# Transformer layer: feed-forward, sparse attention with gated convolution, second feed-forward

A Trainium2 kernel in Tile, and a series of changes to it. Each change is traced through the code, then its result is given.

The kernel streams weights through a ring of raw buffers: `load` issues the transfers, and `split` turns each unit into a high and a low F32R part on ScalarE and VectorE for TensorE to multiply. Work on finished results is queued by unit number with `later` and `early`, and `next` runs whatever is due before it hands out more weight blocks. From the gates on, some pairs of block rows are multiplied by a scheme that needs sums of weight blocks: "S" pairs form them on the fly, while for "P" pairs `prepare` forms them early and stores them in DRAM scratch tiles named `sums{i}`. The feed-forward, the mixer and the second feed-forward share this one stream. Pools with tags reuse SBUF and PSUM slots, and the framework's dependency tracking orders a slot's next writer after its last reader.

## The inputs

The reference program's inputs, by name, type and shape:

~~~text
x: float32 [1, 256, 2048]
meta_tokens: float32 [16, 2048]
ffn1_norm_g: float32 [1, 2048]
ffn1_w_gate: float32 [1, 2048, 5632]
ffn1_w_up: float32 [1, 2048, 5632]
ffn1_w_down: float32 [1, 5632, 2048]
mix_norm_g: float32 [1, 2048]
w_in: float32 [1, 2048, 9808]
q_norm_g: float32 [1, 128]
k_norm_g: float32 [1, 128]
conv_w: float32 [1, 3, 1024]
conv_b: float32 [1, 1024]
w_attn_branch: float32 [1, 1024, 2048]
w_conv_branch: float32 [1, 1024, 2048]
w_out: float32 [1, 2048, 2048]
ffn2_norm_g: float32 [1, 2048]
ffn2_w_gate: float32 [1, 2048, 5632]
ffn2_w_up: float32 [1, 2048, 5632]
ffn2_w_down: float32 [1, 5632, 2048]
~~~

## The kernel

This version passes the check below. Parts that the changes do not touch are left out, as marked.

~~~python
from contextlib import ExitStack
import numpy as np
import concourse.bass as bass
import concourse.tile as tile
from concourse import mybir
from concourse._compat import with_exitstack
F32 = mybir.dt.float32
F32R = mybir.dt.float32r
AF = mybir.ActivationFunctionType
ALU = mybir.AluOpType
AX = mybir.AxisListType
P = 128
D = 2048
KD = D // P
FF = 5632
NF = FF // P
FHALF = NF // 2
SEQ = 256
META = 16
T = META + SEQ
H = 8
G = 2
HD = 128
HI = 16
DI = 64
CW = 1024
KC = CW // P
TOPK = 64
EPS = 1e-6
THETA = 500000.0
NEG = -3.0e38
GONE = -3.4e38
GONE_CUT = -3.2e38
SCALE = HD ** -0.5
TT = [(0, META), (META, P), (META + P, P)]
SEEN = [META, META + P, T]
NKW = DI + HI
SMALL = 3 * KD + 3 * KC + KC + 2 * HD
ROPE = 2 * 16 + 2 * 8
MM_BUFS = 4
SLOTS = 6
SPLIT_BUFS = 4
AHEAD = 3
NT = SEQ // P
WIDE = 512
NG = FF // WIDE
PAIRS = KD // 2
KINDS = "PPCPPPCC"
ORDER = [3, 5, 0, 7, 1, 6, 2, 4]
PARTS = [range(0, 4), range(4, 8), range(8, NG)]
PLAN = [step for gs in PARTS for step in [("up", g) for g in gs] + [("down", gs)]]
SEVEN = (3, 5, 7, 1)
SUMS = ((1, 1, 0), (0, 0, 2), (2, 2, 1), (3, 3, 2))
SEVEN2 = (3, 5, 7, 1, 6)
LATE = (8, 4)
SIDE = 6
def pairs_up(g):
    return list(zip("CCCPCPCC", range(PAIRS)) if g == 0 else zip(KINDS, ORDER))
def pairs_gate(c):
    return list(zip("CCCSCSCC", range(PAIRS)) if c == 0 else zip("CSSCSSCC", [0, 3, 5, 2, 7, 1, 4, 6]))
def pairs_down(gs, half):
    a = list(gs)
    if len(a) > 3:
        kinds, at = [
            ("CCPPCPPC", [(0, 2), (1, 2), (0, 0), (1, 0), (2, 2), (2, 0), (3, 0), (3, 2)]),
            ("CPPCPPCC", [(0, 2), (0, 0), (1, 0), (1, 2), (2, 0), (3, 0), (2, 2), (3, 2)]),
        ][half]
    else:
        kinds, at = [
            ("CCPCPC", [(0, 2), (1, 2), (0, 0), (2, 0), (1, 0), (2, 2)]),
            ("CPCPCC", [(0, 2), (0, 0), (1, 2), (1, 0), (2, 0), (2, 2)]),
        ][half]
    return [(k, a[i], f) for k, (i, f) in zip(kinds, at)]
LINE = 64
PITCH = 5 * LINE
LATER = LINE - META
SUB = 1024
RAW = 2048
class Stream:
    def __init__(self, nc, raw, split_pool):
        self.nc = nc
        self.ring = [(raw, i) for i in range(2 * SLOTS)]
        self.owner, self.pos = {}, 0
        self.split_pools, self.ahead, self.n_tiles = [split_pool], AHEAD, 0
        self.loads, self.subs = [], []
        self.raw, self.ready, self.sums, self.extra = {}, {}, {}, None
        self.n_loaded = self.n_split = self.at = 0
        self.blocks, self.waiting, self.steps = [], [], []
        self.first = []
        self.ahead_of, self.prep = [], []
    def add(self, src, n, width, whole=True):
        per = min(SUB // width, SUB // P)
        for k in range(0, n, per):
            m = min(per, n - k)
            if not whole or k % (2 * per) == 0:
                c = 0
                end = min(n, k + (2 * per if whole else m))
                self.loads.append((src[:, k * width : end * width], (end - k) * width))
            self.subs.append((len(self.loads) - 1, "raw", c, m, width))
            c += m * width
    def add_pair(self, kind, four, ahead):
# ... lines 102 to 104 left out
        if kind == "P":
            src, made = ahead.pop(0)
            self.ahead_of.append((src, made))
            self.add(made, 4, WIDE, False)
            self.add(src[:, WIDE:], 3, WIDE, False)
            return
        g, n = len(self.loads), len(self.subs)
        self.add(ahead.pop(0), 4, WIDE, False)
        self.subs[n:] = [(g, "sums", 0, 2, WIDE), (g, "raw", 0, 2, WIDE), (g + 1, "raw", 0, 2, WIDE), (g + 1, "sums", 2 * WIDE, 1, WIDE)]
        def add(*abc):
            def block(i):
                x = self.extra if i < 3 else self.raw[g + (i - 3) // 2]
                i = i if i < 3 else (i - 3) % 2
                return x[:, i * WIDE : (i + 1) * WIDE]
            def fn():
                self.load(g + 2)
                for to, a, b in abc:
                    self.nc.vector.tensor_add(block(to), block(a), block(b))
            return fn
        self.sums.update({n: add((0, 3, 4), (1, 3, 5)), n + 1: add((3, 1, 4)), n + 2: add((2, 3, 6))})
    def widen(self, raw, split_pool):
        self.ring += [(raw, i) for i in range(6)]
        self.split_pools, self.ahead = [split_pool] + self.split_pools * 2, AHEAD + 2
        self.n_tiles = 0
    def prepare(self, tile_of, n, depth, u0, u1):
        nc = self.nc
        todo = self.ahead_of[:n]
        del self.ahead_of[:n]
        tiles = {}
        def fetch(i):
            if i < len(todo):
                tiles[i] = tile_of(i)
                nc.gpsimd.dma_start(tiles[i], todo[i][0])
        def add(i, out, a, b):
            x = [tiles[i][:, j * WIDE : (j + 1) * WIDE] for j in range(4)]
            nc.vector.tensor_add(x[out], x[a], x[b])
        def store(i):
            nc.gpsimd.dma_start(todo[i][1], tiles.pop(i))
            fetch(i + depth)
        fns = []
        for i in range(len(todo)):
            for out, a, b in SUMS:
                fns.append(lambda i=i, out=out, a=a, b=b: add(i, out, a, b))
            fns[-1] = lambda i=i, fn=fns[-1]: (fn(), store(i))
        first = (u0, lambda: [fetch(i) for i in range(depth)])
        at = [u0 + 4 + n * (u1 - u0 - 4) // len(fns) for n in range(len(fns))]
        if depth == 1:
            at = [u0 + 5 + n // 4 * (u1 - u0) // n_pairs + n % 4 for n_pairs in [len(todo)] for n in range(len(fns))]
        self.prep = [first] + list(zip(at, fns))
    def load(self, upto):
        split = self.subs[self.n_split][0] if self.n_split < len(self.subs) else len(self.loads)
        while self.n_loaded < min(upto, len(self.loads)):
            src, n = self.loads[self.n_loaded]
            m = -(-n // WIDE)
            at = self.pos
            while at + m > len(self.ring) or self.ring[at + m - 1][0] is not self.ring[at][0]:
                at = (at + 1) % len(self.ring)
            slots = self.ring[at : at + m]
            if any(self.owner.get((id(t), i), -1) >= split for t, i in slots):
                return
            for t, i in slots:
                self.owner[id(t), i] = self.n_loaded
            self.pos = (at + m) % len(self.ring)
            t, i = slots[0]
            self.raw[self.n_loaded] = raw = t[:, i * WIDE : i * WIDE + n]
            self.nc.sync.dma_start(raw, src)
            self.n_loaded += 1
    def sum_ahead(self):
        for n in (self.n_split, self.n_split + 1):
            if n in self.sums and self.extra is not None:
                self.sums.pop(n)()
    def split(self, upto):
        nc = self.nc
        while self.n_split < min(upto, len(self.subs)):
# ... lines 179 to 181 left out
            g, kind, c, kk, width = self.subs[self.n_split]
            self.load(len(self.loads))
            n = kk * width
            raw = (self.extra if kind == "sums" else self.raw[g])[:, c : c + n]
            pool = self.split_pools[self.n_tiles % len(self.split_pools)]
            self.n_tiles += 1
            hi = pool.tile([P, SUB], F32R, name="whi")
            lo = pool.tile([P, SUB], F32R, name="wlo")
            to = [x[:, :n] for x in (hi, lo)]
            nc.scalar.activation(to[0], raw, AF.Copy)
            nc.vector.tensor_sub(to[1], raw, to[0].bitcast(F32))
            self.ready[self.n_split] = [
                (hi[:, i * width : (i + 1) * width], lo[:, i * width : (i + 1) * width]) for i in range(kk)
            ]
            self.n_split += 1
            self.load(len(self.loads))
    def later(self, fn, lag=1, least=0):
        self.waiting.append((max(self.at + lag - 1, least), fn))
    def early(self, fn, lag=1, least=0):
        self.first.append((max(self.at + lag - 1, least), fn))
    def run(self, queue, upto):
        due = sorted((w for w in queue if w[0] <= upto), key=lambda w: w[0])
        queue[:] = [w for w in queue if w[0] > upto]
        for _, fn in due:
            fn()
    def next(self):
        if not self.blocks:
            self.run(self.first, self.at)
            if self.steps:
                self.steps.pop(0)()
            self.split(self.at + 1 + self.ahead)
            self.run(self.waiting, self.at)
            while self.prep and self.prep[0][0] <= self.at:
                self.prep.pop(0)[1]()
            self.blocks = self.ready.pop(self.at)
            self.at += 1
        return self.blocks.pop(0)
    def some(self, most):
        out = [self.next()]
        while self.blocks and len(out) < most:
            out.append(self.blocks.pop(0))
        return out
    def rest(self):
        out, self.blocks = self.blocks, []
        return out
    def flush(self):
        while self.first or self.waiting:
            at = min(w[0] for w in self.first + self.waiting)
            self.run(self.first, at)
            self.run(self.waiting, at)
@with_exitstack
# ... lines 233 to 255 left out
):
    nc = tc.nc
    const = ctx.enter_context(tc.tile_pool(name="const", bufs=1))
    raw_pool = ctx.enter_context(tc.tile_pool(name="rawp", bufs=1))
    split_pool = ctx.enter_context(tc.tile_pool(name="splitp", bufs=SPLIT_BUFS))
    hold = ExitStack()
    hp = hold.enter_context(tc.tile_pool(name="hp", bufs=1, side="right"))
    tmp = hold.enter_context(tc.tile_pool(name="tmp", bufs=2, side="right"))
    before = ExitStack()
    psum = before.enter_context(tc.tile_pool(name="psum", bufs=MM_BUFS, space=bass.MemoryType.PSUM))
    ctx.enter_context(tc.manual_schedule())
    st = Stream(nc, raw_pool.tile([P, SLOTS * SUB], F32, name="raw"), split_pool)
    def chunks(src, i0, i1, width=P):
        for i in range(i0, i1):
            st.add(src[i], RAW // width, width)
    def ffn_chunks(wgu, wd, skip=0):
        for c in range(2):
            chunks(wgu, max(skip, c * 2 * FHALF), (c + 1) * 2 * FHALF)
            chunks(wd, c * FHALF, (c + 1) * FHALF)
    for a, b in ((0, 512), (512, 1024), (1024, RAW)):
        st.add(wgu1[0, :, a:b], (b - a) // P, P)
    ffn_chunks(wgu1, wd1, 1)
    units1 = len(st.subs)
    chunks(wk, 0, G)
    st.add(wkw, KD, NKW)
    chunks(wv, 0, G)
    chunks(wqi, 0, 8, 512)
    chunks(wq, 0, 8, 512)
    units2 = len(st.subs)
    chunks(wcv, 0, 3 * KC)
    wg_c, wg_s, w2_c, w2_p = ([w[i] for i in range(w.shape[0])] for w in (wg, wgs, w2, w2p))
    scratch = ctx.enter_context(tc.tile_pool(name="scratch", bufs=1, space=bass.MemoryType.DRAM))
    w2_p = [(w, scratch.tile([P, RAW], F32, name=f"sums{i}")) for i, w in enumerate(w2_p)]
    for c in range(D // WIDE):
        for kind, _ in pairs_gate(c):
            st.add_pair(kind, wg_c, wg_s)
        for i in range(KC // 2):
            st.add(wb[c * KC // 2 + i], 4, WIDE, False)
    for a, b in ((0, 12), (12, KD)):
        for d in range(SIDE):
# ... lines 296 to 300 left out
    const.tile([P, 32], F32, name="lead")
    h = hp.tile([P, KD, T], F32, name="h")
    flat = const.tile([P, KD * 2 * PITCH], F32R, name="act")
    act = flat.rearrange("p (k i t) -> p k i t", i=2, t=PITCH)
    ssq = [hp.tile([P, T], F32, name=f"ssq{i}") for i in range(2)]
    R = hp.tile([P, T], F32, name="R")
    rcol = const.tile([P, 6], F32, name="rcol")
    small = const.tile([P, SMALL], F32, name="small")
    ident = const.tile([P, P], F32, name="ident")
    ones = const.tile([P, P], F32, name="ones")
    r2 = const.tile([P, 2 * NT], F32, name="r2")
    const.tile([P, 32], F32, name="fill")
    tmp.tile([P, 48], F32, name="fill", bufs=1)
# ... lines 314 to 316 left out
    def load_h(k0, k1):
        nc.sync.dma_start(h[:, k0:k1, :], h_in[:, k0:k1, :])
# ... lines 319 to 323 left out
    def tables():
        nc.gpsimd.dma_start(ident, ident_in)
# ... lines 326 to 332 left out
    def mm_tile(name="mm"):
        return psum.tile([P, 512], F32, name=name, tag="mm")
    def aux_tile(name="aux"):
        return psum.tile([P, 2, 512], F32, name=name, tag="aux", bufs=2)
    def mac(ps, whi, wlo, xhi, xlo, first, last):
        nc.tensor.matmul(ps, whi, xhi, start=first, stop=False)
        nc.tensor.matmul(ps, whi, xlo, start=False, stop=False)
        nc.tensor.matmul(ps, wlo, xhi, start=False, stop=last)
    def fmajor(ps, xhi, xlo, n):
        for k in range(n):
            whi, wlo = st.next()
            mac(ps, whi, wlo, xhi(k), xlo(k), k == 0, k == n - 1)
# ... lines 345 to 352 left out
    def joined(out, ps):
        u = tmp.tile([P, T], F32, name="u", tag="sq")[:, :SEQ]
        nc.scalar.activation(u, ps[:, SEQ:], AF.Copy)
        nc.vector.tensor_add(out, ps[:, :SEQ], u)
    def add_to(x, ps, scale, pairs):
        n = x.shape[1]
        if pairs:
            u = tmp.tile([P, T], F32, name="u", tag="sq")[:, :SEQ]
            nc.scalar.activation(u, ps[:, SEQ:], AF.Copy, scale=scale)
        nc.vector.scalar_tensor_tensor(x, ps[:, :n], scale, x, op0=ALU.mult, op1=ALU.add)
        if pairs:
            nc.vector.tensor_add(x, x, u)
    def split_into(hi, lo, src):
        nc.scalar.activation(hi, src, AF.Copy)
        nc.vector.tensor_sub(lo, src, hi.bitcast(F32))
    def parts(at):
        return (lambda k, c0=0, c1=T: act[:, k, 0, at + c0 : at + c1]), (
            lambda k, c0=0, c1=T: act[:, k, 1, at + c0 : at + c1]
        )
    def next_act(d, gain, c0, at):
        x = h[:, d, c0:]
        g = gain[:, d : d + 1]
        hi, lo = (f(d, c0) for f in parts(at))
        nc.scalar.activation(hi, x, AF.Copy, scale=g)
        nc.vector.scalar_tensor_tensor(lo, x, g, hi.bitcast(F32), op0=ALU.mult, op1=ALU.subtract)
    def square(d, c0, act=True):
        x = h[:, d, c0:]
        to = ssq[d % 2][:, c0:]
        sq = to if d < 2 else tmp.tile([P, T], F32, name="sq")[:, c0:]
# ... lines 382 to 388 left out
    def rsqrt(dst, src, shape, scale):
        n, m = shape
        v, y, z = (tmp.tile([P, T], F32, name=f"rs_{i}", bufs=1)[:n, :m] for i in "vyz")
        def root():
            nc.vector.tensor_scalar(v, src, scale, EPS, op0=ALU.mult, op1=ALU.add)
            nc.scalar.activation(z, v, AF.Sqrt)
        def inverse():
            nc.vector.reciprocal(y, z)
            nc.vector.tensor_mul(z, y, y)
            nc.vector.tensor_mul(z, z, v)
            nc.vector.tensor_scalar(z, z, -0.5, 1.5, op0=ALU.mult, op1=ALU.add)
            nc.vector.tensor_mul(dst, y, z)
# ... lines 401 to 404 left out
        def total():
            nc.vector.tensor_add(ssq[0][:, c0:], ssq[0][:, c0:], ssq[1][:, c0:])
# ... lines 407 to 415 left out
        def inverse():
            box[0][1]()
            if columns:
                nc.vector.tensor_mul(wide2[0], R, R)
                for fn in rsqrt(rcol, ps[:, 1, :6], (P, 6), 1.0 / D):
                    fn()
# ... lines 422 to 434 left out
    def ffn(c0, at, done, wait):
        n = T - c0
        a_hi, a_lo = parts(at)
        with tc.tile_pool(name=f"ffn{c0}", bufs=2, reuse_waits="tile") as fp:
            mid = fp.tile([P, FHALF, 2, PITCH], F32R, name="mid", bufs=1)
            i_hi, i_lo = (mid[:, :, i, PITCH - n :] for i in range(2))
            st.prepare(
                lambda i: fp.tile([P, RAW], F32, name="prep", tag="prep", bufs=3),
# ... lines 443 to 445 left out
            def gate(pg, box):
                box["t"] = fp.tile([P, n], F32, name="t")
                nc.vector.tensor_mul(box["t"], pg[:, :n], R[:, c0:])
            def silu(box):
                box["s"] = fp.tile([P, n], F32, name="s")
                nc.scalar.activation(box["s"], box["t"], AF.Silu)
            def times(pu, box):
                box["v"] = fp.tile([P, n], F32, name="v")
                nc.vector.tensor_mul(box["v"], pu[:, :n], R[:, c0:])
                nc.vector.tensor_mul(box["v"], box["v"], box["s"])
# ... lines 456 to 498 left out
    def done1(d):
        st.later(lambda: (next_act(d, gains[1], 0, LATER), square(d, 0)), 2)
    ffn(0, LATER, done1, 10)
    banks, room = [], []
    def bank(tag, name):
        return banks[0].tile([P, WIDE], F32, name=name, tag=tag)
# ... lines 505 to 511 left out
    def both(x):
        return x[:, 0, :], x[:, 1, :]
    def four_of(src, ka, kb):
        return [both(src[:, k, :, j * P : (j + 1) * P]) for k in (ka, kb) for j in range(NT)]
    def plain_half(b11, b12, b21, b22, c1, c2, apart=False):
        if apart:
            w = [st.next(), st.next()]
# ... lines 519 to 528 left out
    def small_tile(name):
        return room[0].tile([P, WIDE], F32, name=f"v{name}", tag=f"v{name}")
    def sums_into(t, x):
        t = t.rearrange("p (f t) -> p f t", f=4)
        nc.vector.tensor_sub(t[:, :2, :], x[:, 0, :].rearrange("p (j t) -> p j t", j=NT), x[:, :, P:])
        nc.vector.tensor_add(t[:, 2, :], x[:, 1, P:], t[:, 0, :])
        nc.vector.tensor_sub(t[:, 3, :], x[:, 1, :P], t[:, 2, :])
# ... lines 536 to 538 left out
        def scaled(j):
            d = 2 * i + j
            nc.scalar.activation(x[:, j, :], h[:, d, META:], AF.Copy, scale=gain[:, d : d + 1])
# ... lines 542 to 544 left out
    def turn_four(to, m, tags, extra=None):
        for j in range(NT):
            ps = bank(tags[j], "pt")
            for f in range(4):
                nc.tensor.transpose(ps[:, f * P : (f + 1) * P], m[j][:, f * P : (f + 1) * P], ident)
            def after(j=j, ps=ps):
                cols = slice(j * P, (j + 1) * P)
                src = ps.rearrange("p (f t) -> p f t", f=4)
                if extra:
                    extra(src, cols)
                for a, b, x in to:
                    split_into(x[:, :, 0, cols], x[:, :, 1, cols], src[:, a:b, :])
            st.later(after)
# ... lines 558 to 563 left out
        def of(tag):
            if tag not in q:
                q[tag] = [bank(tag, tag), 0, {"q2": ns + 2 * nc_, "q3": ns + 2 * nc_, "q4": ns + 2 * nc_, "q8": 2 * nc_}.get(tag, ns)]
            return q[tag]
# ... lines 568 to 604 left out
    with ExitStack() as mix:
        a_hi, a_lo = parts(LATER)
        mp = mix.enter_context(tc.tile_pool(name="mix", bufs=1, reuse_waits="tile"))
        R2 = mp.tile([P, PITCH], F32, name="R2")[:, :T]
        wide2.append(R2)
        zz = [mp.tile([P, 1024], F32, name=f"zz{j}", tag=f"zz{j}") for j in range(2)]
        qiT = mp.tile([P, 8, SEQ], F32, name="qiT", tag="tA")
        qT = mp.tile([P, H, SEQ], F32, name="qT", tag="tB")
        mp.tile([P, H, 2, SEQ], F32R, name="ys", tag="ys")
        for i in range(2):
            mp.tile([P, KC // 2, 2, SEQ], F32R, name=f"cs{i}", tag=f"c{i}")
        st.prepare(
            lambda i: mp.tile([P, RAW], F32, name="prep", tag=("c0", "c1", "ys")[i % 3]),
# ... lines 618 to 620 left out
        ma = short.enter_context(tc.tile_pool(name="mixa", bufs=1, reuse_waits="tile"))
        mw = short.enter_context(tc.tile_pool(name="mixw", bufs=2, reuse_waits="tile"))
        rope = ma.tile([P, 3, ROPE], F32, name="rope")
        cbias = ma.tile([P, 2, T], F32, name="cbias")
        nc.gpsimd.dma_start(rope, rope_in)
        nc.gpsimd.dma_start(cbias, cbias_in)
        vt = [ma.tile([P, G * HD], F32, name=f"vt{j}") for j in range(3)]
        kT = ma.tile([P, G, T], F32, name="kT")
        kiT = ma.tile([P, T], F32, name="kiT")
        acc = [ma.tile([P, T], F32, name=f"acc{j}") for j in range(2)]
        zk = [ma.tile([P, G * HD + NKW], F32, name=f"zk{j}") for j in range(3)]
# ... lines 632 to 644 left out
        def nothing():
            pass
        def squares(ss, z, nh):
            for i in range(nh):
                junk = mw.tile([P, HD], F32, name="junk", bufs=1)[: z.shape[0]]
                nc.scalar.activation(junk, z[:, i, :], AF.Square, accum_out=ss[:, i : i + 1])
        def scaled(z, rr, nh, gain):
            for i in range(nh):
                nc.scalar.activation(z[:, i, :], z[:, i, :], AF.Copy, scale=rr[:, i : i + 1])
            nc.vector.tensor_mul(z, z, gain[:, None, :].to_broadcast([z.shape[0], nh, HD]))
        def rotate(z, j, rows, nh, half, at):
# ... lines 656 to 658 left out
            t = mw.tile([P, 4, P], F32, name="rot", tag="rot", bufs=1)
# ... lines 660 to 666 left out
        def take(dst, ps, j):
            n = TT[j][1]
            nc.scalar.activation(dst[:n], ps, AF.Copy, scale=rcol[:n, 2 * j : 2 * j + 1])
        norm(0, 2, aux_tile("norm"), True)
        zf = {}
        def soft_tile(name):
            return mw.tile([P, 4 * SEEN[1]], F32, name=name, tag="soft", bufs=3)
        def visit(*fns):
            return lambda: [fn() for fn in fns]
        def keep(i, ps, rows):
            if i % 2 == 0:
                zf[i // 2] = soft_tile("zf")[:, : 2 * T].rearrange("p (i t) -> p i t", i=2)
            nc.scalar.activation(zf[i // 2][:rows, i % 2, :], ps[:rows, :T], AF.Copy)
# ... lines 680 to 692 left out
        ki2 = mw.tile([P, 3, 2, DI], F32, name="ki2", tag="cx", bufs=1)
        hss = ma.tile([P, 16], F32, name="hss")
        hrr = ma.tile([P, 16], F32, name="hrr")
        def heads(j, n, nh):
            return (zz[j - 1] if nh == H else zk[j])[:n, : nh * HD].rearrange("p (h d) -> p h d", d=HD)
        def k_squares():
            nc.gpsimd.memset(hss, 1.0)
            for j in (1, 2, 0):
                n = TT[j][1]
                squares(hss[:n, G * j : G * j + G], heads(j, n, G), G)
        def h_norm(m):
            root, inverse = rsqrt(hrr[:, :m], hss[:, :m], (P, m), 1.0 / HD)
            root()
            st.later(inverse)
# ... lines 707 to 749 left out
        def qi_prep():
            for j in (1, 2):
                rotate(zz[j - 1].rearrange("p (h d) -> p h d", d=DI), j, P, HI, DI // 8, 32)
        def qi_steps():
# ... lines 754 to 756 left out
            for i in range(8):
                fns = [lambda i=i: top(1, i)]
                if i % 2 == 0:
                    fns += [lambda p=p: index_two(p) for p in (i, i + 1)]
                steps.append(visit(*fns))
            steps.append(lambda: mask(1))
        st.later(qi_steps)
        def weighed(j, hh, r):
# ... lines 765 to 783 left out
            def after():
                r = soft_tile("relu").rearrange("p (i t) -> p i t", i=4)
                nc.scalar.activation(r, px.rearrange("p a (b t) -> p (a b) t", t=SEQ)[:, :, : SEEN[1]], AF.Relu)
                for b in range(2):
                    for a in range(2):
                        weighed(1, 4 * g + 2 * b + a, r[:, 2 * a + b, :])
# ... lines 790 to 793 left out
            def after():
                r = soft_tile("relu")[:, : 2 * T].rearrange("p (a t) -> p a t", a=2)
                nc.scalar.activation(r, px[:, :, :T], AF.Relu)
                for a in range(2):
                    weighed(2, 2 * p + a, r[:, a, :])
            st.later(after)
        def top(j, i):
            a = acc[j - 1][:, : SEEN[j]]
            m8 = mw.tile([P, 8], F32, name="m8")
            nc.vector.max(out=m8, in_=a)
            nc.vector.match_replace(out=a, in_to_replace=m8, in_values=a, imm_value=GONE)
        def mask(j):
            a = acc[j - 1][:, : SEEN[j]]
            nc.vector.tensor_scalar(a, a, GONE_CUT, NEG, op0=ALU.is_gt, op1=ALU.mult)
            nc.vector.tensor_tensor(a, a, cbias[:, j - 1, : SEEN[j]], op=ALU.min)
        pw, pT = {}, {}
        def heads_of(px, n):
            return px.rearrange("p a (b t) -> p (a b) t", b=n // 2)
        def scores(j, h0):
# ... lines 813 to 820 left out
            def after():
# ... lines 822 to 826 left out
                mx = mw.tile([P, 4], F32, name="mx")[:, :n]
                sm = mw.tile([P, 4], F32, name="sm")[:, :n]
                nc.vector.tensor_reduce(mx, s, axis=AX.X, op=ALU.max, negate=True)
                def power():
                    for i in range(n):
                        nc.scalar.activation(
                            s[:, i, :], s[:, i, :], AF.Exp, bias=mx[:, i : i + 1], accum_out=sm[:, i : i + 1]
                        )
                def share():
                    nc.vector.reciprocal(sm, sm)
                    nc.vector.tensor_mul(s, s, sm[:, :, None].to_broadcast([P, n, w]))
# ... lines 838 to 841 left out
        def p_turn(j, h0):
# ... lines 843 to 851 left out
            def after():
                for i in range(0, n, 2):
                    p = (h0 + i) // 2
                    if j == 1:
                        pT[p] = (
                            mp.tile([P, 2, 2, SEQ], F32, name=f"pTx{p}", tag=f"zz{p % 2}"),
                            mw.tile([META, 2, SEQ], F32, name="pTm"),
                        )
                    tx, tm = pT[p]
                    for b in range(j):
                        nc.scalar.activation(tx[:, :, b, cols], ph[:, i : i + 2, b * P : (b + 1) * P], AF.Copy)
                    nc.vector.tensor_copy(tm[:, :, cols], ph[:META, i : i + 2, j * P : (j + 1) * P])
            st.later(after)
        def values(p):
# ... lines 866 to 873 left out
            st.later(
                lambda: split_into(
                    ys[:, 2 * p : 2 * p + 2, 0, :], ys[:, 2 * p : 2 * p + 2, 1, :], px[:, :, :SEQ]
                )
            )
        def q_prep(j):
            scaled(heads(j, P, H), hrr[:, H * (j - 1) : H * j], H, gq)
            rotate(heads(j, P, H), j, P, H, HD // 8, 0)
        def q_steps():
            left = len(steps)
            new = [lambda j=j: squares(hss[:, H * (j - 1) : H * j], heads(j, P, H), H) for j in (1, 2)]
            new += [lambda: h_norm(2 * H), nothing] + [lambda j=j: q_prep(j) for j in (1, 2)] + [nothing] * 2
            new += [visit(*[lambda j=j: turn(qT, j) for j in (1, 2)]), nothing]
            new += [nothing] * (left + 10 - len(new))
            for g in (0, 4):
                new += [
# ... lines 890 to 895 left out
            for i in range(8):
                new[left + i] = visit(new[left + i], lambda i=i: top(2, i))
            new[left + 8] = visit(new[left + 8], lambda: mask(2))
            for i in range(left):
                new[i] = visit(steps[i], new[i])
            steps[:] = new
        for i in range(2):
            pq = {j: mm_tile(f"pq{j}") for j in (1, 2)}
            tokens(pq, (1, 2))
            for j in (1, 2):
                st.later(lambda i=i, j=j, ps=pq[j]: take(zz[j - 1][:, i * 512 : (i + 1) * 512], ps, j))
        st.later(q_steps)
        while st.prep:
            st.prep.pop(0)[1]()
        ys = mp.tile([P, H, 2, SEQ], F32R, name="ys", tag="ys")
        cs = [mp.tile([P, KC // 2, 2, SEQ], F32R, name=f"cs{i}", tag=f"c{i}") for i in range(2)]
        st.prepare(lambda i: mp.tile([P, RAW], F32, name="prep", tag="tA"), LATE[1], 1, units2 + 14, units2 + 47)
        CV0 = META - 2
        NV = SEQ + 2
        wide = (lambda k: a_hi(k, CV0)), (lambda k: a_lo(k, CV0))
        def narrow(k):
            return act[:, k, :, LATER + META : LATER + T]
        def conv_x(px):
            t = mw.tile([P, 2, NV], F32, name="cx", bufs=1)
            nc.vector.tensor_mul(t[:, 0, :], px[:, :NV], R2[:, CV0:])
            return t
        def conv_c(pcg, t):
            nc.vector.tensor_mul(t[:, 1, :], pcg[:, :NV], t[:, 0, :])
        def conv_first(c, t):
            y = mw.tile([P, SEQ], F32, name="cy")
            nc.scalar.activation(
                y, t[:, 1, :SEQ], AF.Identity, scale=cw[:, c, 0:1], bias=cb[:, c : c + 1]
            )
            return y
        def conv_rest(c, t, y):
            for i in (1, 2):
                nc.vector.scalar_tensor_tensor(
                    y, t[:, 1, i : i + SEQ], cw[:, c, i : i + 1], y, op0=ALU.mult, op1=ALU.add
                )
            nc.gpsimd.tensor_mul(y, y, R[:, META:])
        def conv_b(c, pb, y):
            t = mw.tile([P, SEQ], F32, name="t", tag="cy")
            joined(t, pb)
            nc.vector.tensor_mul(y, t, y)
            to = cs[c // 4][:, c % 4]
            split_into(to[:, 0, :], to[:, 1, :], y)
        for c in range(KC):
            box = {}
            px, pcg, pb = mm_tile("pxc"), mm_tile("pcg"), mm_tile("pb")
            fmajor(px[:, :NV], *wide, KD)
            st.later(lambda px=px, box=box: box.update(x=conv_x(px)))
            fmajor(pcg[:, :NV], *wide, KD)
            st.later(lambda pcg=pcg, box=box: conv_c(pcg, box["x"]))
            st.later(lambda c=c, box=box: box.update(y=conv_first(c, box["x"])), 2)
            st.later(lambda c=c, box=box: conv_rest(c, box["x"], box["y"]), 2)
            paired(pb, narrow, 0, KD, KD)
            st.later(lambda c=c, pb=pb, box=box: conv_b(c, pb, box["y"]))
# ... lines 953 to 958 left out
        banks.append(ctx.enter_context(tc.tile_pool(name="banks", bufs=1, space=bass.MemoryType.PSUM, reuse_waits="tile")))
        for tag in ("q1", "q5", "q6", "q7", "q2", "q3", "q4", "q8"):
            bank(tag, "fill")
        gp = mix.enter_context(tc.tile_pool(name="gates", bufs=1, reuse_waits="tile"))
        room.append(gp)
        st.extra = gp.tile([P, 3 * WIDE], F32, name="extra")
        act1 = act[:, :, :, LATER + META : LATER + T]
        made1 = {i: gp.tile([P, 2, 4 * P], F32R, name=f"made{i}") for i in SEVEN}
        for at, (i, to) in zip((0, 3, 10, 16), made1.items()):
            sums_of_tokens(i, gains[1], to, at)
        ms, merged = {}, []
        places = [[("tA", 4)], [("tB", 4)], [("zz0", 2), ("zz1", 2)], [("c0", 4)]]
        def turn_merged(tags):
            c, m = merged.pop(0)
            assert not st.prep
            to, a = [], 0
            for tag, n in places[c]:
                t = mp.tile([P, n, 2, SEQ], F32R, name=f"ms{c}", tag=tag)
                ms.update({4 * c + a + i: t[:, i] for i in range(n)})
                to.append((a, a + n, t))
                a += n
            turn_four(to, m, tags)
        def gates(c):
# ... lines 982 to 986 left out
                def sigmoids():
                    for j, tag in enumerate(tags):
                        nc.scalar.activation(buf[tag], buf[tag], AF.Sigmoid, scale=rcol[:, 2 + 2 * j : 3 + 2 * j])
                st.later(sigmoids, 2)
            group(
                [(k, lambda i=i: four_of(act1, 2 * i, 2 * i + 1), lambda i=i: made1[i]) for k, i in pairs_gate(c)],
                lambda n: n == 7 and c > 0 and turn_merged(("q6", "q1")), None, after_end, (1, 2, 3, 3),
            )
            sides = [[[bank(tag, "pbr"), 0, KC] for tag in tags] for tags in (("q7", "q6"), ("q1", "q5"))]
            for k in range(KC):
                for side, x in zip(sides, (ys[:, k], cs[k // 4][:, k % 4])):
                    w = st.next()
                    for j in range(NT):
                        mac3(side[j], both(x[:, :, j * P : (j + 1) * P]), w)
            def merge():
                m = [small_tile(f"m{j}") for j in range(NT)]
                for (a, b), side in zip((("q2", "q3"), ("q4", "q8")), sides):
                    for tag, ps in zip((a, b), side):
                        nc.vector.tensor_mul(box[tag], ps[0], box[tag])
                for j, (a, b) in enumerate((("q2", "q4"), ("q3", "q8"))):
                    nc.vector.tensor_add(m[j], box[a], box[b])
                merged.append((c, m))
            st.early(merge)
        for c in range(D // WIDE):
# ... lines 1011 to 1013 left out
        def next_act2(d):
            x, g = h[:, d, META:], gains[2][:, d : d + 1]
            nc.scalar.activation(act2[:, d, 0, :], x, AF.Copy, scale=g)
            nc.vector.scalar_tensor_tensor(
                act2[:, d, 1, :], x, g, act2[:, d, 0, :].bitcast(F32), op0=ALU.mult, op1=ALU.subtract
            )
        spare = flat[:, KD * 2 * SEQ :].rearrange("p (s i t) -> p s i t", i=2, t=4 * P)
        def made_of(i, at=0):
            made[i] = spare[:, len(made)] if len(made) < 2 else more2[len(made) - 2]
            sums_of_tokens(i, gains[2], made[i], at)
        tags = ("q2", "q3", "q4", "q8", "q1", "q5", "q6", "q7")
# ... lines 1025 to 1029 left out
        for d in range(KD):
            if d < SIDE:
                paired(po[d], lambda k: ms[k], 12, KD, KD)
            else:
                po.append(bank(tags[d % 8], "po"))
                paired(po[d], lambda k: ms[k], 0, KD, KD)
            st.later(lambda d=d: add_to(h[:, d, META:], po[d], 1.0, True))
            st.later(lambda d=d: (next_act2(d), square(d, META)), 2)
            if d % 2 and d // 2 in SEVEN2[:2]:
                st.later(lambda d=d: made_of(d // 2), 3)
        st.flush()
    left = ctx.enter_context(tc.tile_pool(name="two", bufs=1, reuse_waits="tile"))
    raw2 = ctx.enter_context(tc.tile_pool(name="raw2", bufs=1, reuse_waits="tile"))
    split2 = ctx.enter_context(tc.tile_pool(name="split2", bufs=2, reuse_waits="tile"))
    st.widen(raw2.tile([P, 3 * SUB], F32, name="raw"), split2)
    room[0] = left
    ht = [left.tile([P, D], F32, name=f"ht{j}") for j in range(NT)]
    more = left.tile([P, 4, 2, 4 * P], F32R, name="more")
    more2 = [left.tile([P, 2, 4 * P], F32R, name=f"made{i}") for i in SEVEN2[2:]]
    for at, i in zip((6, 9, 12), SEVEN2[2:]):
        made_of(i, at)
    mids, waiting, made_mid = {}, [], {}
    part = {g: gs for gs in PARTS for g in gs}
    slot = {g: i for gs in PARTS for i, g in enumerate(gs)}
    def turn_mid(tags):
        if not waiting:
            return
        g, m = waiting.pop(0)
        to = right[0][:, slot[g]]
        mids[g] = to
        ks = [f // 2 for k, gg, f in pairs_down(part[g], 0) if gg == g and k != "C"]
        if ks:
            x = small_tile("m1").rearrange("p (i t) -> p i t", i=2)
        def extra(src, cols):
            if ks:
                nc.scalar.activation(x[:, :, cols], src[:, 2 * ks[0] : 2 * ks[0] + 2, :], AF.Copy)
        turn_four([(0, 4, to)], m, tags, extra)
        if ks:
            t = small_tile("m0")
            two = more[:, slot[g]]
            made_mid[g, 2 * ks[0]] = two
            st.later(lambda: sums_into(t, x), 4)
            st.later(lambda: split_into(two[:, 0, :], two[:, 1, :], t), 5)
    def norm2():
        ps = bank("q6", "norm")
        for j in range(NT):
            t0 = META + j * P
            nc.tensor.matmul(ps[:, 2 * j : 2 * j + 2], ssq[0][:, t0 : t0 + P], ones[:, :2], start=True, stop=True)
        root, inverse = rsqrt(r2, ps[:, : 2 * NT], (P, 2 * NT), 1.0 / D)
        st.later(root)
        st.later(inverse, 2)
    def turn_h(q, j, tag):
        ps = bank(tag, "pht")
        for i in range(4):
            t0 = META + j * P
            nc.tensor.transpose(ps[:, i * P : (i + 1) * P], h[:, 4 * q + i, t0 : t0 + P], ident)
        st.later(lambda: nc.scalar.activation(ht[j][:, q * WIDE : (q + 1) * WIDE], ps, AF.Copy))
    def up_group(g):
        def hook(n):
# ... lines 1089 to 1097 left out
        def after_end(q, buf, tags):
            for tag in tags:
                nc.vector.tensor_add(buf[tag], q[tag][0], buf[tag])
            def silus():
                for j, tag in enumerate(tags):
                    nc.scalar.activation(buf[tag], buf[tag], AF.Silu, scale=r2[:, 2 * j : 2 * j + 1])
# ... lines 1104 to 1106 left out
            def products():
                m = [small_tile(f"m{j}") for j in range(NT)]
                for j, (u, s) in enumerate((("q4", "q2"), ("q8", "q3"))):
                    nc.vector.scalar_tensor_tensor(
                        m[j], buf[u], r2[:, 2 * j : 2 * j + 1], buf[s], op0=ALU.mult, op1=ALU.mult
                    )
                waiting.append((g, m))
            st.later(products, 2)
        group(
# ... lines 1116 to 1118 left out
    PLACES = {"q2": (0, 0), "q3": (1, 0), "q4": (0, 1), "q8": (1, 1)}
    def down_group(gs, final):
        for half in range(2):
            pairs = pairs_down(gs, half)
            def place(tag, half=half):
                j, c = PLACES[tag]
                c = half * 2 * WIDE + c * WIDE
                return j, c, ht[j][:, c : c + WIDE]
            met = dict.fromkeys(PLACES, 0)
            def add_half(tag, x, place=place, met=met):
                j, c, to = place(tag)
                nc.vector.scalar_tensor_tensor(to, x, 0.5, to, op0=ALU.mult, op1=ALU.add)
                met[tag] += 1
                if final and met[tag] == 2:
                    nc.sync.dma_start(out[j * P : (j + 1) * P, c : c + WIDE], to)
            def after_end(q, buf, tags, add_half=add_half):
                for tag in tags:
                    add_half(tag, q[tag][0])
            group(
                [
                    (k, lambda g=g, f=f: four_of(mids[g], f, f + 1), lambda g=g, f=f: made_mid[g, f])
                    for k, g, f in pairs
                ],
                lambda n: n == 1 and half == 0 and turn_mid(("q6", "q1")), add_half, after_end,
                () if final and half == 1 else (1, 2, 3, 4),
            )
    right = []
    for kind, at in PLAN:
# ... lines 1147 to 1150 left out
        if at == 0:
            st.run(st.waiting, st.at + 2)
            hold.close()
            right.append(ctx.enter_context(tc.tile_pool(name="mid", bufs=1, side="right", reuse_waits="tile")))
            wide_mid = right[0].tile([P, len(PARTS[0]) * 8 * SEQ + 56], F32R, name="mid")
            right[0] = wide_mid[:, : len(PARTS[0]) * 8 * SEQ].rearrange("p (s f i t) -> p s f i t", f=4, i=2, t=SEQ)
    st.flush()
_INS = [
# ... lines 1159 to 1161 left out
def _tiles(w, n):
    k, cols = w.shape[0] // P, w.shape[1] // n
    return np.ascontiguousarray(w.reshape(k, P, cols, n).transpose(2, 1, 0, 3)).reshape(cols, P, k * n)
def _chunks(tiles):
    flat = np.ascontiguousarray(tiles.transpose(1, 0, 2)).reshape(P, -1, RAW)
    return np.ascontiguousarray(flat.transpose(1, 0, 2))
def _pairs(a, b):
    return np.ascontiguousarray(np.stack([_tiles(a, P), _tiles(b, P)], 1)).reshape(-1, P, KD * P)
def _first(wgu):
    wgu[:4] = wgu[:4].reshape(4, P, 4, -1).transpose(2, 1, 0, 3).reshape(4, P, KD * P)
    return wgu
def _down(w):
    return _chunks(np.concatenate([_tiles(w[: FF // 2], P), _tiles(w[FF // 2 :], P)]))
def _quads(kind, w0, w1, i, j0, j1):
    rows = [w[2 * i * P : (2 * i + 2) * P, j * WIDE : (j + 1) * WIDE].reshape(2, P, WIDE) for w, j in ((w0, j0), (w1, j1))]
    (a11, a12), (a21, a22) = rows
    return np.concatenate(
        {"C": [a12, a11, a22, a21], "P": [a21, a22, a11, a12], "S": [a21, a11, a22, a12]}[kind], 1
    )
def _by_kind(chunks, kinds):
    return [np.stack([x for k, x in chunks if k == kind]) for kind in kinds]
def _gates(ga, gc):
    return _by_kind([(k, _quads(k, ga, gc, i, c, c)) for c in range(D // WIDE) for k, i in pairs_gate(c)], "CS")
# ... lines 1185 to 1194 left out
def _columns(g):
    return np.ascontiguousarray(g.reshape(-1, P).T)
# ... lines 1197 to 1208 left out
def _cbias():
    t = META + np.arange(SEQ).reshape(2, P).T[:, :, None]
    return np.where(np.arange(T)[None, None, :] <= t, np.float32(0), np.float32(NEG)).astype(np.float32)
def _layout(x, meta_tokens, ffn1_norm_g, ffn1_w_gate, ffn1_w_up, ffn1_w_down, mix_norm_g, w_in, q_norm_g,
# ... lines 1213 to 1216 left out
    a["small"] = np.ascontiguousarray(
        np.concatenate(
            [
                _columns(ffn1_norm_g[0]),
                _columns(mix_norm_g[0]),
                _columns(ffn2_norm_g[0]),
                conv_w[0].reshape(3, KC, P).transpose(2, 1, 0).reshape(P, 3 * KC),
                _columns(conv_b[0]),
                np.broadcast_to(q_norm_g[0][None], (P, HD)),
# ... lines 1226 to 1249 left out
def kernel(**inputs):
# ... lines 1251 to 1255 left out
    for name in _INS:
        x = np.ascontiguousarray(laid[name])
        arrays[f"in_{name}_dram"] = x
        args.append(nc.dram_tensor(f"in_{name}_dram", x.shape, mybir.dt.from_np(x.dtype), kind="ExternalInput").ap())
    args.append(nc.dram_tensor("out_0_dram", (SEQ, D), F32, kind="ExternalOutput").ap())
# ... lines 1261 to 1266 left out
~~~

## The check

Each version is built for the chip and then run in the instruction-level simulator with its race detector on. The run must end, and the outputs must be finite and agree with the reference within bounds. A version can fail by a data race (a PSUM bank conflict among them), a semaphore race, a deadlock, NaN or inf, wrong values, a read of memory that it has not written, or a refusal by the build. The simulator fills memory that was never written with NaN and refuses most reads of bytes that still belong to an earlier tile. Tile gives a tile its slot at its first write; tiles of one tag take their slots in the order in which the code first writes them, while other ready work may be reordered; a deadlock over slots is found when the kernel is built.

## Change 1, to the kernel above

~~~diff
--- before.py
+++ after.py
@@ -52,7 +52,7 @@
 SEVEN = (3, 5, 7, 1)
 SUMS = ((1, 1, 0), (0, 0, 2), (2, 2, 1), (3, 3, 2))
 SEVEN2 = (3, 5, 7, 1, 6)
-LATE = (8, 4)
+LATE = (8, 3, 4)
 SIDE = 6
 def pairs_up(g):
     return list(zip("CCCPCPCC", range(PAIRS)) if g == 0 else zip(KINDS, ORDER))
@@ -62,13 +62,13 @@
     a = list(gs)
     if len(a) > 3:
         kinds, at = [
-            ("CCPPCPPC", [(0, 2), (1, 2), (0, 0), (1, 0), (2, 2), (2, 0), (3, 0), (3, 2)]),
-            ("CPPCPPCC", [(0, 2), (0, 0), (1, 0), (1, 2), (2, 0), (3, 0), (2, 2), (3, 2)]),
+            ("CCPPPPPC", [(1, 2), (2, 2), (0, 0), (0, 2), (1, 0), (2, 0), (3, 0), (3, 2)]),
+            ("CPPPPPCC", [(1, 2), (0, 0), (0, 2), (1, 0), (2, 0), (3, 0), (2, 2), (3, 2)]),
         ][half]
     else:
         kinds, at = [
-            ("CCPCPC", [(0, 2), (1, 2), (0, 0), (2, 0), (1, 0), (2, 2)]),
-            ("CPCPCC", [(0, 2), (0, 0), (1, 2), (1, 0), (2, 0), (2, 2)]),
+            ("CCPPPC", [(0, 2), (1, 2), (0, 0), (1, 0), (2, 0), (2, 2)]),
+            ("CPPPCC", [(0, 2), (0, 0), (1, 0), (2, 0), (1, 2), (2, 2)]),
         ][half]
     return [(k, a[i], f) for k, (i, f) in zip(kinds, at)]
 LINE = 64
@@ -123,7 +123,7 @@
             return fn
         self.sums.update({n: add((0, 3, 4), (1, 3, 5)), n + 1: add((3, 1, 4)), n + 2: add((2, 3, 6))})
     def widen(self, raw, split_pool):
-        self.ring += [(raw, i) for i in range(6)]
+        self.ring += [(raw, i) for i in range(4)]
         self.split_pools, self.ahead = [split_pool] + self.split_pools * 2, AHEAD + 2
         self.n_tiles = 0
     def prepare(self, tile_of, n, depth, u0, u1):
@@ -150,7 +150,7 @@
         at = [u0 + 4 + n * (u1 - u0 - 4) // len(fns) for n in range(len(fns))]
         if depth == 1:
             at = [u0 + 5 + n // 4 * (u1 - u0) // n_pairs + n % 4 for n_pairs in [len(todo)] for n in range(len(fns))]
-        self.prep = [first] + list(zip(at, fns))
+        self.prep = sorted(self.prep + [first] + list(zip(at, fns)), key=lambda x: x[0])
     def load(self, upto):
         split = self.subs[self.n_split][0] if self.n_split < len(self.subs) else len(self.loads)
         while self.n_loaded < min(upto, len(self.loads)):
@@ -908,8 +908,11 @@
         while st.prep:
             st.prep.pop(0)[1]()
         ys = mp.tile([P, H, 2, SEQ], F32R, name="ys", tag="ys")
-        cs = [mp.tile([P, KC // 2, 2, SEQ], F32R, name=f"cs{i}", tag=f"c{i}") for i in range(2)]
-        st.prepare(lambda i: mp.tile([P, RAW], F32, name="prep", tag="tA"), LATE[1], 1, units2 + 14, units2 + 47)
+        def half_of(i):
+            return mp.tile([P, KC // 2, 2, SEQ], F32R, name=f"cs{i}", tag=f"c{i}")
+        cs = [half_of(0)]
+        st.prepare(lambda i: mp.tile([P, RAW], F32, name="prep", tag="c1"), LATE[1], 1, units2, units2 + 24)
+        st.prepare(lambda i: mp.tile([P, RAW], F32, name="prep", tag="tA"), LATE[2], 1, units2 + 14, units2 + 47)
         CV0 = META - 2
         NV = SEQ + 2
         wide = (lambda k: a_hi(k, CV0)), (lambda k: a_lo(k, CV0))
@@ -937,6 +940,8 @@
             t = mw.tile([P, SEQ], F32, name="t", tag="cy")
             joined(t, pb)
             nc.vector.tensor_mul(y, t, y)
+            if c == KC // 2:
+                cs.append(half_of(1))
             to = cs[c // 4][:, c % 4]
             split_into(to[:, 0, :], to[:, 1, :], y)
         for c in range(KC):
@@ -1041,10 +1046,10 @@
     left = ctx.enter_context(tc.tile_pool(name="two", bufs=1, reuse_waits="tile"))
     raw2 = ctx.enter_context(tc.tile_pool(name="raw2", bufs=1, reuse_waits="tile"))
     split2 = ctx.enter_context(tc.tile_pool(name="split2", bufs=2, reuse_waits="tile"))
-    st.widen(raw2.tile([P, 3 * SUB], F32, name="raw"), split2)
+    st.widen(raw2.tile([P, 2 * SUB], F32, name="raw"), split2)
     room[0] = left
     ht = [left.tile([P, D], F32, name=f"ht{j}") for j in range(NT)]
-    more = left.tile([P, 4, 2, 4 * P], F32R, name="more")
+    more = left.tile([P, 5, 2, 4 * P], F32R, name="more")
     more2 = [left.tile([P, 2, 4 * P], F32R, name=f"made{i}") for i in SEVEN2[2:]]
     for at, i in zip((6, 9, 12), SEVEN2[2:]):
         made_of(i, at)
@@ -1060,16 +1065,32 @@
         ks = [f // 2 for k, gg, f in pairs_down(part[g], 0) if gg == g and k != "C"]
         if ks:
             x = small_tile("m1").rearrange("p (i t) -> p i t", i=2)
+        both_src = []
         def extra(src, cols):
             if ks:
                 nc.scalar.activation(x[:, :, cols], src[:, 2 * ks[0] : 2 * ks[0] + 2, :], AF.Copy)
+            both_src.append(src)
+            if len(ks) > 1 and len(both_src) == NT:
+                p0, p1 = (p[:, 2 * ks[1] : 2 * ks[1] + 2, :] for p in both_src)
+                t = small_tile("m0")
+                u = t.rearrange("p (f t) -> p f t", f=4)
+                two = made_mid[g, 2 * ks[1]] = more[:, 4]
+                nc.scalar.activation(u[:, 1, :], p1[:, 0, :], AF.Copy)
+                nc.vector.tensor_sub(u[:, 0, :], p0[:, 0, :], u[:, 1, :])
+                nc.vector.tensor_sub(u[:, 1, :], u[:, 1, :], p1[:, 1, :])
+                nc.vector.tensor_add(u[:, 2, :], p1[:, 1, :], u[:, 0, :])
+                nc.vector.tensor_sub(u[:, 3, :], p0[:, 1, :], u[:, 2, :])
+                st.later(lambda: split_into(two[:, 0, :], two[:, 1, :], t), 2)
         turn_four([(0, 4, to)], m, tags, extra)
         if ks:
-            t = small_tile("m0")
             two = more[:, slot[g]]
             made_mid[g, 2 * ks[0]] = two
-            st.later(lambda: sums_into(t, x), 4)
-            st.later(lambda: split_into(two[:, 0, :], two[:, 1, :], t), 5)
+            box = {}
+            def first_sums():
+                box["t"] = small_tile("m0")
+                sums_into(box["t"], x)
+            st.later(first_sums, 4)
+            st.later(lambda: split_into(two[:, 0, :], two[:, 1, :], box["t"]), 5)
     def norm2():
         ps = bank("q6", "norm")
         for j in range(NT):
~~~

This change marks more down-projection pairs as "P", prepares the scratch sums in an extra batch through tag `c1`, shrinks the widened ring, and builds a second set of sums in `turn_mid`. Two things are to be checked: whether the `c1` batch is stored before `half_of(1)` is first written, and whether `more[:, 4]` and the `m0` tiles hold each group's sums until their last reads.

The `c1` call takes `LATE[1]` = 3 entries at depth 1 from `units2` to `units2 + 24`. Sums of entry i are due at `units2 + 5 + 8 * i` plus 0 to 3, so the last store is issued at `units2 + 24`. `chunks(wcv, 0, 3 * KC)` adds 48 units for eight rounds, six each, so `conv_b` with `c == KC // 2` runs from `units2 + 30`. The sorted merge keeps both batches queued. `half_of(1)` is thus first written after the store, and its `c1` slot waits for that store's read.

Two "P" pairs in one group occur only at slot 0 of the four-group parts, groups 0 and 4. `PLAN` places the whole down step of part 0 before `("up", 4)`, so `more[:, 4]` is rewritten after its last read. Block 4 adds 4 KiB per partition, which the smaller second raw tile gives back. With `turn_mid` at unit A, the second sums fill `m0` at A and are split at A + 1; `first_sums` writes the next `m0` at A + 3 and is split at A + 4, the same units as in the kernel above, so the next `products` meets no later reader. Each VectorE operation that forms the second sums has one PSUM input, the most that the Trainium skill's page "PSUM — Partial Sum Buffer" allows.

Verdict: it passes the check.

Result: the version passed the check.

## Change 2, on top of change 1

~~~diff
--- before.py
+++ after.py
@@ -67,8 +67,8 @@
         ][half]
     else:
         kinds, at = [
-            ("CCPPPC", [(0, 2), (1, 2), (0, 0), (1, 0), (2, 0), (2, 2)]),
-            ("CPPPCC", [(0, 2), (0, 0), (1, 0), (2, 0), (1, 2), (2, 2)]),
+            ("CCPCPC", [(0, 2), (1, 2), (0, 0), (2, 0), (1, 0), (2, 2)]),
+            ("CPCPCC", [(0, 2), (0, 0), (1, 2), (1, 0), (2, 0), (2, 2)]),
         ][half]
     return [(k, a[i], f) for k, (i, f) in zip(kinds, at)]
 LINE = 64
~~~

This change restores the earlier kinds and order of pairs for the three-group down part, so `(2, 0)` there is a "C" pair. Two things are to be checked: whether the `st.prepare` counts still cover exactly the `w2_p` tiles that remain, and whether each pair in the new order finds its `mids` and `made_mid` entries written, including a last group whose `ks` is empty.

"P" pairs number 2 + 10 * 5 = 52 in `pairs_up`, 20 in the four-group parts and now 4 in the last part. `ahead_of` therefore holds 76 entries, against 78 in the version it starts from. `prepare` takes `todo = self.ahead_of[:n]` and deletes the same entries, and a slice past the end is only shorter. Counts that drain 78 drain 76: a fixed count still reaches the end, and one measured from the list falls by the same two.

In half 0, (2, 0) now stands at index 3. The hook calls `turn_mid` at `n == 1`, and its `after` has lag 1, so `mids` of the last group is written at the next unit; pair 2, four units, still lies between. That group's `ks` is empty, so `if ks:` skips its sums, and its pairs are all "C".

Both halves mark only (0, 0) and (1, 0) as "P". Those groups have `ks` = [0] and so keys `(g, 0)`. (0, 0) keeps its index, and (1, 0) moves one later in each half.

Verdict: it passes the check.

Result: the version passed the check.

## Change 3, on top of change 1

~~~diff
--- before.py
+++ after.py
@@ -62,8 +62,8 @@
     a = list(gs)
     if len(a) > 3:
         kinds, at = [
-            ("CCPPPPPC", [(1, 2), (2, 2), (0, 0), (0, 2), (1, 0), (2, 0), (3, 0), (3, 2)]),
-            ("CPPPPPCC", [(1, 2), (0, 0), (0, 2), (1, 0), (2, 0), (3, 0), (2, 2), (3, 2)]),
+            ("CCPPCPPC", [(0, 2), (1, 2), (0, 0), (1, 0), (2, 2), (2, 0), (3, 0), (3, 2)]),
+            ("CPPCPPCC", [(0, 2), (0, 0), (1, 0), (1, 2), (2, 0), (3, 0), (2, 2), (3, 2)]),
         ][half]
     else:
         kinds, at = [
~~~

This change restores the earlier kinds and order of pairs for the four-group down parts, leaving one "P" pair per group and half. Two things are to be checked: whether every remaining `w2_p` tile is stored by some `st.prepare` batch before its load, and whether `turn_mid` and `pairs_down` agree on the `made_mid` keys when no group has a second entry in `ks`.

Each four-group part now has 4 + 4 "P" pairs instead of 5 + 5. With 52 from `pairs_up` and 6 from the last part, `ahead_of` holds 74 entries, four fewer than in the version it starts from. `prepare` removes its batch from the front with `del self.ahead_of[:n]`, and a call that meets fewer entries makes a shorter batch; even an empty one builds no `at` and divides nothing. Counts that drained 78 leave none of 74, whether they are fixed or measured from the list.

`turn_mid` reads only `pairs_down(part[g], 0)`. There the "P" pairs are (0, 0) to (3, 0), or (0, 0) to (2, 0) in the last part, and half 1 marks the same ones. So `ks` is [0] for all eleven groups, the keys are `(g, 0)`, and `more[:, slot[g]]` uses blocks 0 to 3. Block 4 is neither written nor read.

The group turned at `n == 1` has its sums split with lag 5. Its pair (3, 0) stands at index 6 in half 0, with three "P" pairs of four units each between.

Verdict: it passes the check.

Result: the version passed the check.

## Change 4, to the kernel above

~~~diff
--- before.py
+++ after.py
@@ -123,7 +123,7 @@
             return fn
         self.sums.update({n: add((0, 3, 4), (1, 3, 5)), n + 1: add((3, 1, 4)), n + 2: add((2, 3, 6))})
     def widen(self, raw, split_pool):
-        self.ring += [(raw, i) for i in range(6)]
+        self.ring += [(raw, i) for i in range(4)]
         self.split_pools, self.ahead = [split_pool] + self.split_pools * 2, AHEAD + 2
         self.n_tiles = 0
     def prepare(self, tile_of, n, depth, u0, u1):
@@ -150,7 +150,7 @@
         at = [u0 + 4 + n * (u1 - u0 - 4) // len(fns) for n in range(len(fns))]
         if depth == 1:
             at = [u0 + 5 + n // 4 * (u1 - u0) // n_pairs + n % 4 for n_pairs in [len(todo)] for n in range(len(fns))]
-        self.prep = [first] + list(zip(at, fns))
+        self.prep = sorted(self.prep + [first] + list(zip(at, fns)), key=lambda x: x[0])
     def load(self, upto):
         split = self.subs[self.n_split][0] if self.n_split < len(self.subs) else len(self.loads)
         while self.n_loaded < min(upto, len(self.loads)):
~~~

This change gives the widened ring four slots of the second raw tile instead of six, and makes `prepare` merge its entries into `self.prep` in sorted order. Two things are to be checked: whether `load` with the smaller ring always has `self.raw[g]` and the loads of `sums` in place when `split` needs them, and whether sorting keeps each fetch, add and store in its required order.

The ring grows from 12 slots to 16, and the second raw tile still has columns for six. A load takes at most four slots, so it fits in either raw tile. `split` calls `self.load(len(self.loads))` before it reads `self.raw[g]`; `load` returns only at a slot owned by load g or later, and while g is missing every owner is below g, so g is always reached.

Only "S" pairs use the functions in `self.sums`, and `pairs_up` and `pairs_down` name only "C" and "P". The gates' "S" units are all consumed before `widen`, on the 12 slots that this change leaves alone.

The `tA` call follows `while st.prep:`, so it merges with an empty list. Its fetch is at `units2 + 14` and its sums at offsets 19 to 22, 27 to 30, 35 to 38 and 43 to 46, already ascending. For deeper batches the times start at `u0 + 4` and do not decrease with n. The sort is stable, so each fetch, sum and store keeps its place.

Verdict: it passes the check.

Result: the version passed the check.

## Change 5, on top of change 1

~~~diff
--- before.py
+++ after.py
@@ -150,7 +150,7 @@
         at = [u0 + 4 + n * (u1 - u0 - 4) // len(fns) for n in range(len(fns))]
         if depth == 1:
             at = [u0 + 5 + n // 4 * (u1 - u0) // n_pairs + n % 4 for n_pairs in [len(todo)] for n in range(len(fns))]
-        self.prep = sorted(self.prep + [first] + list(zip(at, fns)), key=lambda x: x[0])
+        self.prep = [first] + list(zip(at, fns))
     def load(self, upto):
         split = self.subs[self.n_split][0] if self.n_split < len(self.subs) else len(self.loads)
         while self.n_loaded < min(upto, len(self.loads)):
~~~

This change makes `prepare` assign a fresh list to `self.prep` instead of merging the new entries with those already there. Two things are to be checked: whether the fetches, sums and stores queued for the `c1` batch still run when the `tA` batch is prepared right after it, and whether every `w2_p` scratch tile is written before `st.load` reads it.

The `c1` call and the `tA` call stand on adjacent lines, and neither `next` nor the `while st.prep:` loop, which run entries of `self.prep`, comes between them. The first call takes three entries, deletes them with `del self.ahead_of[:n]` and leaves 13 items in `self.prep`: one opening fetch and 3 * 4 sums, every fourth one carrying `store(i)`. The second call then executes `self.prep = [first] + list(zip(at, fns))` with 1 + 16 items of its own. The 13 items are discarded before any has run, so no fetch, sum or store of the `c1` batch is issued.

The scratch tiles of those three entries were already queued by `self.add(made, 4, WIDE, False)`. Their writer is the `nc.gpsimd.dma_start(todo[i][1], tiles.pop(i))` in the discarded `store`, and the `tA` batch takes the four entries after them. When `load` reaches them, `nc.sync.dma_start(raw, src)` reads a `sums{i}` tile that was never written. The simulator supplies NaN there.

Verdict: it produces NaN or inf.

Result: the version produced NaN or inf.

~~~text
NonfiniteError: sums71_149 has 131072 nan elements, 100%
~~~
